# A change to a kernel

A Trainium2 kernel in raw Bass. Each change is traced through the code before it is run; then its result is given, and at the end why.

## The inputs

From the reference program:

~~~python
D_MODEL = 1024
BATCH = 1
SEQ = 128
DEPTH = 1
DEC_BATCH = 1
DEC_SEQ = 512
PAST_LEN = 128
GRID_W = 64
POOL_WIDTH = 512
POOL_GROUPS = 4
POOL_GROUP_DIM = POOL_WIDTH // POOL_GROUPS
POOL_WINDOWS = (2, 4, 8, 16)
N_RET_HEADS = 4
RET_DK = 128
RET_DV = 256
RET_QK_WIDTH = N_RET_HEADS * RET_DK
RET_V_WIDTH = N_RET_HEADS * RET_DV
IN_WIDTH = POOL_WIDTH + 2 * RET_QK_WIDTH + 2 * RET_V_WIDTH
RET_CHUNK = 128
N_BRANCHES = 2
N_EXPERTS = 16
EXPERT_FF = 2816
EC_CAPACITY_FACTOR = 2
ROPE_BASE = 10000.0
EPS = 1e-6
kernel_name = "hybrid_pool_retention_ec_moe_diffusion_step"
_drawn_inputs = setup_inputs
def setup_inputs(seed: int = 0) -> dict:
    key = jax.random.key(seed)
    ks = jax.random.split(key, 26)
    f32 = jnp.float32
    nrm = lambda k, shape, s: jax.random.normal(k, shape, f32) * s
    gamma0 = 1.0 - 2.0 ** (-5.0 - np.arange(N_RET_HEADS, dtype=np.float32))
    decay_init = jnp.asarray(np.log(-np.log(gamma0)).astype(np.float32))
    return {
        "x_prompt": nrm(ks[0], (BATCH, SEQ, D_MODEL), 1.0),
        "x_sample": nrm(ks[1], (DEC_BATCH, DEC_SEQ, D_MODEL), 1.0),
        "c": nrm(ks[2], (DEC_BATCH, D_MODEL), 1.0),
        "state_ret": nrm(ks[3], (DEC_BATCH, DEPTH, 2, N_RET_HEADS, RET_DK, RET_DV), 1.0),
        "c_ctx": nrm(ks[4], (D_MODEL,), 1.0),
        "w_ada": nrm(ks[5], (DEPTH, D_MODEL, 6 * D_MODEL), 0.5 * D_MODEL ** -0.5),
        "b_ada": nrm(ks[6], (DEPTH, 6 * D_MODEL), 0.02),
        "norm1_g": 1.0 + nrm(ks[7], (DEPTH, D_MODEL), 0.02),
        "w_in": nrm(ks[8], (DEPTH, D_MODEL, IN_WIDTH), D_MODEL ** -0.5),
        "w_pool": nrm(ks[9], (DEPTH, POOL_GROUPS, POOL_GROUP_DIM, POOL_GROUP_DIM), POOL_GROUP_DIM ** -0.5),
        "pool_scale": 1.0 + nrm(ks[10], (DEPTH, POOL_WIDTH), 0.02),
        "w_pool_out": nrm(ks[11], (DEPTH, POOL_WIDTH, D_MODEL), POOL_WIDTH ** -0.5),
        "ret_decay": decay_init[None, None, :] + nrm(ks[12], (DEPTH, 2, N_RET_HEADS), 0.05),
        "ret_gn_g": 1.0 + nrm(ks[13], (DEPTH, RET_V_WIDTH), 0.02),
        "w_ret_out": nrm(ks[14], (DEPTH, RET_V_WIDTH, D_MODEL), RET_V_WIDTH ** -0.5),
        "w_branch_gate": nrm(ks[15], (DEPTH, D_MODEL, N_BRANCHES * D_MODEL), D_MODEL ** -0.5),
        "b_branch_gate": nrm(ks[16], (DEPTH, N_BRANCHES * D_MODEL), 0.02),
        "w_out": nrm(ks[17], (DEPTH, D_MODEL, D_MODEL), D_MODEL ** -0.5),
        "norm2_g": 1.0 + nrm(ks[18], (DEPTH, D_MODEL), 0.02),
        "w_router": nrm(ks[19], (DEPTH, D_MODEL, N_EXPERTS), D_MODEL ** -0.5),
        "w_exp_gate": nrm(ks[20], (DEPTH, N_EXPERTS, D_MODEL, EXPERT_FF), D_MODEL ** -0.5),
        "w_exp_up": nrm(ks[21], (DEPTH, N_EXPERTS, D_MODEL, EXPERT_FF), D_MODEL ** -0.5),
        "w_exp_down": nrm(ks[22], (DEPTH, N_EXPERTS, EXPERT_FF, D_MODEL), EXPERT_FF ** -0.5),
        "final_norm_g": 1.0 + nrm(ks[23], (D_MODEL,), 0.02),
    }
def setup_inputs(seed=0):
    import zlib
    import numpy as np
    out = dict(_drawn_inputs(seed))
    spreads = {}
    factors = {'pool_scale': 8.0,
     'ret_gn_g': 8.0,
     'b_branch_gate': 8.0,
     'norm2_g': 8.0,
     'final_norm_g': 2.907}
    for name, (base, spread) in spreads.items():
        noise = np.random.default_rng([zlib.crc32(name.encode()), seed]).standard_normal(out[name].shape)
        drawn = base * np.exp(spread * noise) if base else spread * noise
        out[name] = __import__('jax').numpy.asarray(drawn.astype(out[name].dtype))
    for name, factor in factors.items():
        out[name] = (out[name] * factor).astype(out[name].dtype)
    return out
~~~

## The kernel

This version passes the check below. Parts that the changes do not touch are left out, as marked.

~~~python
import numpy as np
import concourse.bass as bass
from concourse import mybir
from contextlib import ExitStack
F32 = mybir.dt.float32
F32R = mybir.dt.float32r
I32 = mybir.dt.int32
U32 = mybir.dt.uint32
ALU = mybir.AluOpType
ACT = mybir.ActivationFunctionType
AX = mybir.AxisListType
P = 128
D = 1024
# ... lines 14 to 24 left out
NE = 16
# ... lines 26 to 44 left out
Q = P // 4
NX = 3
FC = FH // 4
DC = D // 4
RING = 12
STEPS = 2 * NE
# ... lines 51 to 67 left out
LISTS = Q + NE
# ... lines 69 to 96 left out
    row, col = (tok // GRID_W).astype(np.float32), (tok % GRID_W).astype(np.float32)
# ... lines 98 to 117 left out
SPLITS = [b for b in BLOCKS[WHOLE:] if b[0] != "ada"]
NTH = {b: i + 1 for i, b in enumerate(SPLITS)}
# ... lines 120 to 130 left out
    on = [[("on", h - 1, u)] if h else [] for u in range(3)]
# ... lines 132 to 179 left out
class Plan:
    def __init__(self, units, banks):
        self.at = {u: i for i, (u, _) in enumerate(units)}
        self.engine = [e for _, e in units]
        self.banks = banks
        self.n = len(units)
    def bank(self, u):
# ... lines 187 to 205 left out
def build(nc, x_prompt, x_sample, c, state_ret, c_ctx, w_ada, b_ada, norm1_g, w_in, w_pool, pool_scale,
# ... lines 207 to 209 left out
    with ctx:
        base = 16512
        def at(name, offset, shape, dt=F32):
            return nc.alloc_sbuf_tensor_at(name, shape, dt, offset=base + offset)
# ... lines 214 to 267 left out
        dead = place[0]
        a1_raw = [at(f"a1_raw{i}", o, [P, 2, D]) for i, o in enumerate((A, A + 8192, A + 16384, A + 24576, A + 32768,
                                                                        RT + 8192, RT + 16384, A))]
        aw_hi = [at(f"aw_hi{i}", dead + 16384 * i, [P, WB], F32R)[:] for i in range(2)] + [wt_hi[:, 0, :], wt_hi[:, 1, :]]
        aw_lo = [at(f"aw_lo{i}", dead + 16384 * i + 8192, [P, WB], F32R)[:] for i in range(2)] + [wt_lo[:, 0, :], wt_lo[:, 1, :]]
# ... lines 273 to 282 left out
        pool_a = at("pool_a", dead, [P, 2, 544])
        gtmp = at("gtmp", dead + 4352, [P, 2, HALF])
        rtmp = at("rtmp", dead + 6912, [P, 2, HALF])
        po_tmp = at("po_tmp", dead + 4352, [P, 2, 384])
        g1_b = [at("g1_sample", dead + 22528, [P, D]), at("g1_prompt", dead + 10240, [P, D])]
        gs2_b = [at("gs2_sample", dead + 26624, [P, D]), at("gs2_prompt", dead + 14336, [P, D])]
        adar = at("adar", dead + 25856, [96, P])
        assert dead + 25856 + 512 <= 229344 - base
        ring = [at(f"ring{i}", o, [P, PIECE]) for i, o in enumerate(
            (98304, 110592, 0, 11264, 22528, 62464, 159744, 73728, 147456, 86016, 135168, 122880))]
        lone = {3: at("lone3", A + 51200, [P, 2 * FH]), 7: at("lone7", dead + 11264, [P, 2 * FH])}
        lead = {t: i for i, t in enumerate(t for t in range(FIRST) if t not in lone)}
        def wt(b, wide, extra, out):
            return out[b[1]] if b[0] == "wo" else extra[:] if SLOT[b] == 2 else wide[:, SLOT[b], :]
# ... lines 297 to 303 left out
        r_tmp = [at("r_tmp0", 121856, [P, 512]), at("r_tmp1", dead, [P, 512])]
        x2_sq = at("x2_sq", dead + 7168, [P, D])
        h2_t = at("h2_t", RT + 8192, [P, 2, D])
        h2 = at("h2", RT + 16384, [P, 2, D])
        sh2_b = [at("sh2_sample", dead + 3072, [P, D]), at("sh2_prompt", dead + 18432, [P, D])]
        aff_t = [at("aff_sample", dead + 8192, [LISTS, 2, L_S // 2]), at("aff_prompt", 123904, [NE, 2, L_P])]
        aff = at("aff", 109568, [P, NT, NE])
        back_f, back_v = (at(name, dead + 4608 + 256 * n, [LISTS, C_S]) for n, name in enumerate(("back_f", "back_v")))
        list_tmp = at("list_tmp", dead + 4096, [P, 4 * 2 * NE])
        top_v = at("top_v", dead + 30816, [LISTS, NX * Q])
        top_i = at("top_i", dead + 31200, [LISTS, CAP], U32)
        top_f = at("top_f", dead + 31584, [LISTS, NX * Q])
        x_g, xs_t = at("x_g", dead, [P, NX, DC]), at("xs_t", dead + 3072, [P, NX, KT * Q])
        silu_g, hid = at("silu_g", dead + 6144, [P, NX, FC]), at("hid", dead + 10368, [P, NX, FC])
        hid_t, hid_last = at("hid_t", dead + 14592, [P, FTH, NX * Q]), at("hid_last", dead + 18816, [P, FTH, NX * Q])
        g2_q, out_rows = at("g2_q", dead + 23040, [P, 2, DC]), at("out_rows", dead + 25088, [P, NX, DC])
        idx_all = at("idx_all", dead + 32544, [P, NE, NI], I32)
        gate_all = at("gate_all", dead + 32160, [P, NE, NX])
        gate_cur = at("gate_cur", dead + 32352, [P, NX])
        idx_gather = at("idx_gather", dead + 32384, [P, NI], I32)
        idx_scatter = at("idx_scatter", dead + 32416, [P, NI], I32)
        warm_idx, warm_rows = at("warm_idx", dead + 32448, [16, 1], I32), at("warm_rows", dead + 8192, [16, P])
        fg_b = at("fg_b", A + 36864, [P, D])
# ... lines 327 to 333 stand in the diff
        own_low = at("own_low", A + 60416, [P, 2, FN])
        xu_a, xu_b = at("xu_a", A + 33792, [P, KT // 2, 16, Q // 2]), at("xu_b", 98304 + 11264, [P, KT // 2, 4, Q // 2])
        xs_n = at("xs_n", 171008, [P, NX, KT * Q])
        v_pair, own_sum, v_back = (at(n, dead + 18816 + 1408 * i, [P, 2, FN]) for i, n in enumerate(("v_pair", "own_sum", "v_back")))
        v_both = at("v_both", dead + 29184, [P, FN])
        gate_p = at("gate_p", dead + 30496, [P, FTH, Q // 2])
# ... lines 340 to 349 left out
        bank = [ctx.enter_context(nc.psum_tensor(f"bank{i}", [P, 512], F32)) for i in range(8)]
        ada_ps = bank[7]
        h2_dram = nc.dram_tensor("h2_scratch", (T + Q - C_P, D), F32, kind="Internal").ap()
        acc_dram = nc.dram_tensor("acc_scratch", (T + Q - C_P, D), F32, kind="Internal").ap()
# ... lines 354 to 356 left out
        def sem(name):
            return ctx.enter_context(nc.semaphore(name))
# ... lines 359 to 368 left out
        s_x2, s_fg = sem("s_x2done"), sem("s_fg")
# ... lines 370 to 377 left out
        s_kdec, s_qdec = sem("s_kdec"), sem("s_qdec")
        s_state, s_stdma = sem("s_state"), sem("s_stdma")
        s_mv, s_osq, s_on = sem("s_mv"), sem("s_osq"), sem("s_on")
        s_adar, s_adaw, s_bc = sem("s_adar"), sem("s_adaw"), sem("s_bc")
        s_gmul, s_ghi, s_glo = sem("s_gmul"), sem("s_ghi"), sem("s_glo")
        acc_read["state"], acc_read["product"] = s_state, s_gmul
        s_outr, s_outp = sem("s_outr"), sem("s_outp")
        s_last, s_row, s_rsq, s_rsum, s_rroot, s_rfin = (sem(n) for n in ("s_last", "s_row", "s_rsq", "s_rsum", "s_rroot", "s_rfin"))
        s_pool, s_pooled = sem("s_pool"), sem("s_pooled")
        s_x2in = [sem(f"s_x2in{i}") for i in range(NT)]
        s_mixfree = sem("s_mixfree")
        dve_step, act_step = sem("dve_step"), sem("act_step")
        s_sh2, s_lg = [sem(f"s_sh2{i}") for i in range(2)], sem("s_lg")
        wo_full, wo_read = sem("wo_full"), sem("wo_read")
        s_h2, s_h2w, s_acc = sem("s_h2"), [sem(f"s_h2w{i}") for i in range(NT)], sem("s_acc")
# ... lines 393 to 400 left out
        sums_done, e_comb, e_evict, e_pair, e_up = (sem(n) for n in ("sums_done", "e_comb", "e_evict", "e_pair", "e_up"))
        s_up2, s_upt, x_dve, x_act, s_xn2 = (sem(n) for n in ("s_up2", "s_upt", "x_dve", "x_act", "s_xn2"))
# ... lines 403 to 409 left out
        def scratch_rows(lt):
            r0 = SPARE_END + lt * P if lt < NS else 0
            return slice(r0, r0 + P)
        def w_source(b):
            kind, i = b
            col = {"ada": 0, "u": 0, "v": 1536, "g": 2560, "sr": D, "ro": 0, "sp": 0}
            mat = {"ada": w_ada, "sr": w_branch_gate, "sp": w_branch_gate, "ro": w_ret_out}
            if kind == "a1":
                ks, cs = slice(256 * (i % 4), 256 * (i % 4) + 256), slice(i // 4 * D, i // 4 * D + D)
                return w_ada[0, ks, cs].rearrange("(k p) f -> p k f", p=P), D
            if kind == "qk":
                return w_in[0, 256 * i:256 * (i + 1), 512:512 + D].rearrange("(k p) f -> p k f", p=P), D
            if kind == "po":
                return w_pool_out[0, :, i * 512:(i + 1) * 512].rearrange("(k p) f -> p k f", p=P), 512
            if kind == "wo":
                return w_out[0, 256 * i:256 * (i + 1), :].rearrange("(k p) f -> p k f", p=P), D
# ... lines 426 to 446 left out
        def _(sp):
# ... lines 448 to 470 left out
            for n in range(11, len(BLOCKS)):
# ... lines 472 to 476 left out
                else:
                    sp.wait_ge(w_lo_done, NTH[left])
# ... lines 479 to 485 left out
            def down(slot, i, e, half):
                src = w_exp_down[0, expert_at(e), (1 - half) * FH:(2 - half) * FH, :].rearrange("a (p f) d -> p (a f d)", f=FTH)\
                    [:, DOWN_AT[i] * D:(DOWN_AT[i] + DOWN_N[i]) * D]
                sp.dma_start(ring[slot][:, 0:DOWN_N[i] * D], src).then_inc(e_landed[slot], 16)
# ... lines 490 to 537 left out
            for i in range(4):
                sp.wait_ge(e_used, STEPS * RING - 4 + i + 1)
# ... lines 540 to 549 left out
        def _(pool):
# ... lines 551 to 568 left out
            pool.dma_start(lgam[:].rearrange("p a b -> p (a b)"),
                           ret_decay[0:1].rearrange("a d h -> a (d h)").to_broadcast([P, 2 * H])).then_inc(s_decay, 16)
# ... lines 571 to 612 left out
            for cnd in range(2):
                pool.dma_start(g1_b[cnd].rearrange("p (j q) -> p j q", j=8),
                               ada_row(2, cnd).to_broadcast([P, 8, P])).then_inc(s_bc, 16)
                pool.dma_start(gs2_b[cnd].rearrange("p (j q) -> p j q", j=8),
                               ada_row(4, cnd).to_broadcast([P, 8, P])).then_inc(s_bc, 16)
# ... lines 618 to 656 left out
            def load_sh2(cnd):
                pool.dma_start(sh2_b[cnd].rearrange("p (j q) -> p j q", j=8),
                               ada_row(3, cnd).to_broadcast([P, 8, P])).then_inc(s_sh2[cnd], 16)
# ... lines 660 to 681 left out
            def prompt_slots(c):
                return slice(c * Q, c * Q + C_P)
# ... lines 684 to 703 left out
            for cnd in range(2):
                for q in range(4):
                    pool.dma_start(g2_q[q * Q:(q + 1) * Q, cnd, :].rearrange("p (j q) -> p j q", j=2),
                                   ada_row(5, cnd)[:, 2 * q:2 * q + 2, :].to_broadcast([Q, 2, P])).then_inc(s_g2, 16)
# ... lines 708 to 731 left out
                pool.wait_ge(s_hold, 2 * e + 2)
                hold()
                scatter()
# ... lines 735 to 749 stand in the diff
            for j, x in enumerate(ROW_ORDER):
                if j == 0:
                    pool.wait_ge(s_outp, 16)
                else:
                    pool.wait_ge(s_out, 16 * NS)
                pool.wait_ge(s_rfin, j + 1)
                rows, idx = (ys_rows, idx_last[:, x:x + 1]) if x < 2 else (yp_rows, idx_all[:, NE - 1, x:x + 1])
                pool.indirect_dma_start(rows, bass.IndirectOffsetOnAxis(idx, 0), out_rows[:, x, :], None).then_inc(s_outr, 16)
        def qk_t(kind, lt, tr):
            src = tr(("t", kind, lt))
            dst = (q_t if kind == "q" else k_t)[:, :, lt * P:(lt + 1) * P]
            nc.scalar.activation(dst, src[:, :].rearrange("p (a b) -> p a b", a=H), ACT.Copy).then_inc(tr_read["act"], 1)
        def on_t(h, u, tr):
# ... lines 763 to 765 left out
            nc.scalar.activation(dst, src, ACT.Copy).then_inc(tr_read["act"], 1)
        @block.scalar
        def _(act):
# ... lines 769 to 774 left out
            def split(nth):
                if nth > len(SPLITS):
                    return
                b = SPLITS[nth - 1]
                act.wait_ge(*landed(INDEX[b]))
                if b == ("v", 0):
                    act.wait_ge(qk_used, 2)
                elif b == ("v", 1):
                    act.wait_ge(s_rope, 2 * NT)
                elif b == ("v", 2):
                    act.wait_ge(qk_used, 1)
                elif b[0] != "wo":
                    act.wait_ge(acc_full, LAST_UNIT[USED_BEFORE[b]])
                else:
                    act.wait_ge(acc_full, LAST_UNIT[SPLITS[min(nth - SPLIT_T, NTH["po", 1]) - 1]])
                nc.scalar.activation(hi_of(b), raw(INDEX[b]), ACT.Copy).then_inc(w_hi_done, 1)
            def acc(u):
                act.wait_ge(acc_full, ACC.full(u))
                return bank[ACC.bank(u)]
            def tr(u):
                act.wait_ge(tr_full, TR.full(u))
                return bank[TR.bank(u)]
            def decay_steps():
# ... lines 798 to 801 left out
                nc.scalar.activation(cdec[:], lgam[:], ACT.Exp, scale=float(P)).then_inc(s_tab, 1)
            def decay_tables():
                act.wait_ge(s_pow, 16)
                act.wait_ge(acc_full, ACC.full(("k", NT - 1)))
                for h in range(H):
                    nc.scalar.activation(qfp[:, h, :], pows[:, 2, :], ACT.Exp, scale=lgam[:, 0, h:h + 1]).then_inc(s_tab, 1)
                    nc.scalar.activation(qbp[:, h, :], pows[:, 3, :], ACT.Exp, scale=lgam[:, 1, h:h + 1]).then_inc(s_tab, 1)
# ... lines 809 to 818 left out
            def square(lt):
# ... lines 820 to 824 left out
                nc.scalar.activation(small[:, 16 + lt:17 + lt], small[:, lt:lt + 1], ACT.Sqrt, bias=small[:, 46:47],
                                     scale=1.0 / D).then_inc(s_sqrt, 1)
            def a1_out(c):
                nc.scalar.activation(a1_row[:, c, :], acc(("a1", c))[:, :], ACT.Copy).then_inc(acc_read["act"], 1)
            def qk_split(i, kk):
# ... lines 830 to 832 left out
                nc.scalar.activation(aw_hi[i][:, cs], raw(8 + i)[:, cs], ACT.Copy).then_inc(wq_hi_done, 1)
            def h_hi(u):
                k, lo, hi, n = H_UNITS[u]
                act.wait_ge(s_htmp, n)
                nc.scalar.activation(act_hi[:, k, lo:hi], xn_t[:, k, lo:hi], ACT.Copy).then_inc(s_hhi, 1)
# ... lines 838 to 846 left out
            nc.scalar.activation(cols[:, 16:N_VEC], tr(("vec", 1, 0))[:, 0:N_VEC - 16], ACT.Copy).then_inc(tr_read["act"], 1)
# ... lines 848 to 888 left out
            def v_out(i, lt):
                nc.scalar.activation(v_n[:, i % 2, lt, :], acc(("v", i, lt))[:, 0:DV], ACT.Copy).then_inc(acc_read["act"], 1)
            def o_out(h, u):
# ... lines 892 to 895 left out
                nc.scalar.activation(o_raw[:, 2 * u:2 * u + n, :], src, ACT.Copy).then_inc(acc_read["act"], 1)
# ... lines 897 to 923 left out
            for b in MAIN:
                kind, i = b
                if kind == "sp" and i == 0:
                    for z in range(8):
                        act.wait_ge(s_gmul, 16 + z + 1)
                        g, f = z // 2, z % 2
                        nc.scalar.activation(py_hi[:, g, f * HALF:(f + 1) * HALF], rtmp[:, z % 2, :], ACT.Copy)\
                          .then_inc(s_ghi, 1)
                split(NTH[b] + 1)
                for cc in range(4 if kind == "po" else 2):
                    for f in range(2):
                        if kind == "g" and i == 1 and cc == 0 and f == 1:
                            nc.scalar.activation(adar[:], tr(("ada", 0, 0))[0:96, 0:P], ACT.Copy).then_inc(tr_read["act"], 1)
# ... lines 937 to 939 left out
                            nc.scalar.activation(small[:, 60:61], small[:, 24:25], ACT.Copy).then_inc(s_adar, 1)
                        if kind == "g" and i == 1 and cc == 1 and f == 0:
                            on_t(H - 1, 2, tr)
                        span = slice(f * HALF, (f + 1) * HALF)
                        if kind == "g":
# ... lines 945 to 950 left out
                            nc.scalar.activation(ret_hi[:, ct, span], rtmp[:, q % 2, :], ACT.Copy).then_inc(s_ghi, 1)
                            q += 1
                        elif kind == "u":
                            ct = 2 * i + cc
                            src = acc((kind, i, cc, f))[:, 0:HALF]
                            nc.scalar.activation(pooled[:, ct, span], src, ACT.Copy).then_inc(acc_read["act"], 1)
# ... lines 957 to 961 left out
                            dst, b0 = (mix, 8) if kind == "sr" else (sig_p, 0)
                            nc.scalar.activation(dst[:, ct, span], src, ACT.Sigmoid, bias=bbg[:, b0 + ct:b0 + ct + 1])\
                              .then_inc(acc_read["act"], 1)
# ... lines 965 to 977 stand in the diff
                tick(nc.scalar.activation(x2_sq[:], x2[:, X2_POS[lt], :], ACT.Square, accum_out=small[:, lt:lt + 1]))
                nc.scalar.activation(small[:, 16 + lt:17 + lt], small[:, lt:lt + 1], ACT.Sqrt, bias=small[:, 46:47],
                                     scale=1.0 / D).then_inc(s_sqrt, 1)
            def h2_to_t(i):
                if i >= 2:
                    act.wait_ge(s_lg, i - 1)
                for j in range(2):
                    src = tr(("h2", ORDER[i], j))
                    nc.scalar.activation(h2_t[:, i % 2, j * 512:(j + 1) * 512], src[:, :], ACT.Copy)\
# ... lines 987 to 990 left out
            def aff_to_t(i, n):
                src = tr(("af", i, 0))
                rows = NE if i else LISTS
                nc.scalar.activation(aff_t[i][:, 0, :], src[0:rows, 0:n], ACT.Copy).then_inc(tr_read["act"], 1)
# ... lines 995 to 1008 left out
            def unit_copies(e, src):
                x0, x1 = (src[:, x, :].rearrange("p (i k t) -> p i k t", k=2, t=Q) for x in range(2))
                own = src[:, 2, :].rearrange("p (i k t) -> p i k t", k=2, t=Q)
                lo, hi = slice(0, Q // 2), slice(Q // 2, Q)
                nc.scalar.activation(unit(V1)[:, :, lo], x0[:, :, 0, lo], ACT.Copy)
                nc.scalar.activation(unit(V1)[:, :, hi], x1[:, :, 1, hi], ACT.Copy, scale=-1.0)
                nc.scalar.activation(unit(V2)[:, :, lo], x1[:, :, 1, lo], ACT.Copy)
                nc.scalar.activation(unit(V2)[:, :, hi], x0[:, :, 0, hi], ACT.Copy, scale=-1.0)
                nc.scalar.activation(unit(R11)[:, :, hi], own[:, :, 0, lo], ACT.Copy)
                nc.scalar.activation(unit(R12)[:, :, lo], own[:, :, 0, lo], ACT.Copy)
                nc.scalar.activation(unit(R22)[:, :, hi], own[:, :, 1, lo], ACT.Copy)
                nc.scalar.activation(unit(R21)[:, :, lo], own[:, :, 1, lo], ACT.Copy).then_inc(x_act, 1 if e is None else 2)
            def evictions(r):
                n = 10 * r
                act.wait_ge(e_used, RING * r + RING + FIRST + POS["g", 3] + 1)
                act.wait_ge(e_comb, r + 1)
                act.wait_ge(e_hid, NX * r + NX)
                nc.scalar.activation(v_both[:], bank[4][:, 0:FN], ACT.Copy).then_inc(e_evict, 1)
                nc.scalar.activation(own_low[:, 0, :], bank[0][:, FN:FC], ACT.Copy, scale=low).then_inc(e_evict, 1)
                nc.scalar.activation(own_low[:, 1, :], bank[0][:, 0:FN], ACT.Copy, scale=low).then_inc(e_evict, 1)
                nc.scalar.activation(v_back[:, 0, :], bank[2][:, FN:FC], ACT.Copy).then_inc(e_evict, 1)
                nc.scalar.activation(v_back[:, 1, :], bank[2][:, 0:FN], ACT.Copy).then_inc(e_evict, 1)
                nc.scalar.activation(silu_g[:, 2, :], bank[0][:, 0:FC], ACT.Copy).then_inc(e_evict, 1)
                act.wait_ge(e_evict, n + 6)
                act.wait_ge(e_pair, 7 * r + 2)
                for c in range(4):
                    rows = slice(c * Q, c * Q + Q // 2)
                    nc.scalar.activation(silu_g[rows, 2, :], bank[1][rows, 0:FC], ACT.Copy).then_inc(e_evict, 1)
            def silu(r):
                act.wait_ge(e_pair, 7 * r + 6)
                nc.scalar.activation(silu_g[:, 0:2, :], silu_g[:, 0:2, :], ACT.Silu).then_inc(e_silu, 1)
                act.wait_ge(e_comb, r + 2)
                nc.scalar.activation(gate_p[:], gate_p[:], ACT.Silu).then_inc(e_silu, 1)
            def up_copy(r):
                act.wait_ge(e_used, RING * r + RING + FIRST + RING)
                nc.scalar.activation(silu_g[:, 2, :], bank[UP_BANK[2]][:, 0:FC], ACT.Copy).then_inc(s_up2, 1)
            def even_step(e):
# ... lines 1046 to 1050 left out
                nc.scalar.activation(xs_t[:, 0:2, :], xs_n[:, 0:2, :], ACT.Copy)
                half = xs_n[:, 2, :].rearrange("p (k t) -> p k t", t=Q)[:, :, 0:Q // 2]
                for j in range(2):
                    ins = nc.scalar.activation(xs_t[:, 2, :].rearrange("p (k t) -> p k t", t=Q)[:, :, j * Q // 2:(j + 1) * Q // 2],
                                               half, ACT.Copy)
# ... lines 1056 to 1063 left out
            for x in range(NX):
                nc.scalar.activation(silu_g[:, x, :], bank[x][:, 0:FC], ACT.Silu).then_inc(e_silu if x < 2 else e_comb, 1)
            with act.Fori(0, NE - 1) as e:
                even_step(e)
                odd_step(e)
            evictions(STEPS - 2)
# ... lines 1070 to 1075 stand in the diff
                act.wait_ge(s_fin[lt], 16)
                nc.scalar.activation(y_sq[:], y_tile[:, lt, :], ACT.Square, accum_out=small[:, lt:lt + 1])\
                  .then_inc(act_step, 1)
                act.wait_ge(act_step, NT + j + 1)
                nc.scalar.activation(small[:, 16 + lt:17 + lt], small[:, lt:lt + 1], ACT.Sqrt, bias=small[:, 46:47],
                                     scale=1.0 / D).then_inc(s_sqrt, 1)
            def row_square(j):
                x = ROW_ORDER[j]
                act.wait_ge(s_row, j + 1)
                nc.scalar.activation(hid[:, x, 0:DC], out_rows[:, x, :], ACT.Square,
# ... lines 1086 to 1092 stand in the diff
                y_root(j)
            row_square(0)
            for j in range(1, NX):
                row_square(j)
                row_root(j - 1)
            row_root(NX - 1)
        @block.vector
        def _(dve):
# ... lines 1101 to 1105 left out
            def split(nth):
                if nth > len(SPLITS):
                    return
                b = SPLITS[nth - 1]
                dve.wait_ge(w_hi_done, nth)
                nc.vector.tensor_tensor(lo_of(b), raw(INDEX[b]), hi_of(b).bitcast(F32), ALU.subtract).then_inc(w_lo_done, 1)
            def acc(u):
                dve.wait_ge(acc_full, ACC.full(u))
                return bank[ACC.bank(u)]
            def tr(u):
                dve.wait_ge(tr_full, TR.full(u))
                return bank[TR.bank(u)]
# ... lines 1118 to 1143 left out
            def qk_split(i, kk):
                dve.wait_ge(wq_hi_done, 2 * i + kk + 1)
                cs = slice(kk * D, (kk + 1) * D)
# ... lines 1147 to 1169 left out
            nc.vector.tensor_tensor(ada_t[:, 0:8, :], ada_ps[:, A1_SH:A1_SH + 16].rearrange("p (a b) -> p a b", b=2),
                                    bada[:, 0:8].unsqueeze(2).to_broadcast([P, 8, 2]), ALU.add).then_inc(s_ada0, 1)
            def scale(i, src, landed):
# ... lines 1173 to 1307 left out
            tick(nc.vector.tensor_tensor(ada_t[:, 16:48, :], ada_ps[:, 32:96].rearrange("p (a b) -> p a b", b=2),
                                         bada[:, 16:48].unsqueeze(2).to_broadcast([P, 32, 2]), ALU.add))
            nc.vector.scalar_tensor_tensor(out=ada_t[:, 32:40, :], in0=ada_t[:, 32:40, :], scalar=1.0,
                                           in1=n2g.unsqueeze(2).to_broadcast([P, KT, 2]), op0=ALU.add, op1=ALU.mult)\
              .then_inc(s_ada, 1)
            z = 0
            for b in MAIN:
                kind, i = b
                if kind == "sp" and i == 0:
                    for g in range(4):
                        for f in range(2):
                            span = slice(f * HALF, (f + 1) * HALF)
# ... lines 1320 to 1328 left out
                split(NTH[b] + 1)
                for cc in range(4 if kind == "po" else 2):
                    for f in range(2):
                        span = slice(f * HALF, (f + 1) * HALF)
# ... lines 1333 to 1351 left out
                        elif kind == "po":
                            ct = 4 * i + cc
                            span = slice(*PO_SPAN[f])
# ... lines 1355 to 1360 left out
                                dve.wait_ge(acc_read["dve"], DVE_READ_RO)
                            nc.vector.tensor_tensor(po_tmp[:, z % 2, 0:n], src, sig_p[:, ct, span], ALU.mult)\
                              .then_inc(acc_read["dve"], 1)
                            dve.wait_ge(acc_read["dve"], DVE_READ[kind, i, cc, f])
# ... lines 1365 to 1374 stand in the diff
                cnd = int(lt == NS)
                dve.wait_ge(s_x2in[lt], 16)
                for c in range(2):
                    n = 2 * i + c
                    cs = slice(c * 512, (c + 1) * 512)
# ... lines 1380 to 1382 left out
                    nc.vector.tensor_tensor(r_tmp[c][:], bank[WO_BANKS[i % 3][c]][:, :], g1_b[cnd][:, cs], ALU.mult)\
# ... lines 1384 to 1386 left out
            def second_norm(i):
# ... lines 1388 to 1396 left out
                for c in range(2):
                    cs = slice(c * 512, (c + 1) * 512)
# ... lines 1399 to 1402 left out
            def softmax(group, lo, n):
                dve.wait_ge(s_lg, 1 if group == 0 else NT)
                lg = bank[LG_BANK[lo]][:, lo * NE:(lo + n) * NE].rearrange("p (a b) -> p a b", a=n)
                rows = aff[:, lo:lo + n, :]
                a, b = small[:, 48 + lo:48 + lo + n], small[:, 40 + lo:40 + lo + n]
                tick(nc.vector.reduce_max(a, lg, AX.X))
                nc.vector.tensor_tensor(rows, lg, a.unsqueeze(2).to_broadcast([P, n, NE]), ALU.subtract).then_inc(s_rmax, 1)
                dve.wait_ge(s_rexp, group + 1)
                tick(nc.vector.reduce_sum(a, rows, AX.X))
                tick(nc.vector.reciprocal(b, a))
                nc.vector.tensor_tensor(rows, rows, b.unsqueeze(2).to_broadcast([P, n, NE]), ALU.mult).then_inc(s_aff, 1)
            def top_k(group, cap, c0):
                dve.wait_ge(tr_read["act"], TR_ACT["af", group, 0])
                src = 0
                for r in range(cap // 8):
                    o = slice(c0 + 8 * r, c0 + 8 * r + 8)
                    cur = aff_t[group][:, src, :]
                    rows = slice(0, NE if group else LISTS)
                    tick(nc.vector.max(top_v[rows, o], cur))
                    if group == 0 and r + 1 == cap // 8:
                        nc.vector.tensor_copy(back_v[:], top_v[:, 0:C_S][:, ::-1]).then_inc(s_topp, 1)
                    nc.vector.max_index(top_i[rows, o], top_v[rows, o], cur).then_inc(s_top, 1)
                    if r + 1 < cap // 8:
                        tick(nc.vector.match_replace(out=aff_t[group][:, 1 - src, :], in_to_replace=top_v[rows, o],
# ... lines 1427 to 1491 left out
            def unit_sums(src, n):
# ... lines 1493 to 1499 left out
                ins.then_inc(x_dve, n)
# ... lines 1501 to 1521 left out
            def combine(r):
# ... lines 1523 to 1549 left out
                nc.vector.tensor_tensor(gate_p[:], turned[:, :, 0:Q // 2], turned[:, :, Q // 2:], ALU.add).then_inc(e_comb, 1)
            def hidden(r, out):
                for x in range(2):
# ... lines 1553 to 1555 left out
                    nc.vector.tensor_tensor(hid[:, x, :], silu_g[:, x, :], bank[UP_BANK[x]][:, 0:FC], ALU.mult).then_inc(e_mul, 1)
# ... lines 1557 to 1565 left out
                nc.vector.tensor_tensor(out[:, :, 2 * Q:].rearrange("p f (j t) -> p f j t", j=2),
                                        turned.rearrange("p f (j t) -> p f j t", j=2),
                                        gate_p[:].unsqueeze(2).to_broadcast([P, FTH, 2, Q // 2]), ALU.mult).then_inc(e_hid, 1)
# ... lines 1569 to 1588 left out
            def products(i):
                for x in range(NX):
                    dve.wait_ge(e_silu if x < 2 else e_comb, x % 2 + 1)
                    nc.vector.tensor_tensor(hid[:, x, :], silu_g[:, x, :], bank[UP_BANK[x]][:, 0:FC], ALU.mult).then_inc(e_mul, 1)
# ... lines 1593 to 1607 left out
            def rows_second(e):
                nc.vector.tensor_copy(idx_scatter[:].unsqueeze(1), idx_all[:, expert_at(e), :]).then_inc(e_idx, 1)
                for x in range(NX):
                    scaled(hid[:, x, 0:DC], x).then_inc(e_out, 1)
                for x in range(NX):
                    dve.wait_ge(e_out, 2 * NX * e + NX + x + 1)
                    nc.vector.tensor_tensor(out_rows[:, x, :], out_rows[:, x, :], hid[:, x, 0:DC], ALU.add).then_inc(e_rows, 1)
# ... lines 1615 to 1651 left out
            step_sums(STEPS - 2)
            down_done(STEPS - 2)
            rows_first(NE - 1)
            combine(STEPS - 2)
            hidden(STEPS - 2, hid_last)
            def y_scale(j):
# ... lines 1658 to 1660 left out
                nc.vector.scalar_tensor_tensor(out=y_tile[:, lt, :], in0=y_tile[:, lt, :], scalar=small[:, 24 + lt:25 + lt],
                                               in1=fg_b[:], op0=ALU.mult, op1=ALU.mult).then_inc(s_y, 1)
            def row_sum(j):
                x = ROW_ORDER[j]
                dve.wait_ge(s_last, j + 1)
                nc.vector.scalar_tensor_tensor(out=hid[:, x, 0:DC], in0=bank[x][:, 0:DC], scalar=gate_cur[:, x:x + 1],
                                               in1=g2_q[:, x // 2, :], op0=ALU.mult, op1=ALU.mult).then_inc(e_out, 1)
                dve.wait_ge(e_rows, NX * (NE - 1) + x + 1)
                dve.wait_ge(e_out, done + NX + j + 1)
                nc.vector.tensor_tensor(out_rows[:, x, :], out_rows[:, x, :], hid[:, x, 0:DC], ALU.add).then_inc(s_row, 1)
            def row_scale(j):
                x = ROW_ORDER[j]
                dve.wait_ge(s_rroot, j + 1)
# ... lines 1674 to 1685 stand in the diff
                row_sum(j)
            for j in range(NX):
                row_scale(j)
        @block.tensor
        def _(pe):
            mm = nc.tensor.matmul
            def acc(u):
# ... lines 1693 to 1695 left out
                return bank[ACC.bank(u)]
            def tr(u):
# ... lines 1698 to 1700 left out
                return bank[TR.bank(u)]
# ... lines 1702 to 1704 left out
            def ada(b):
# ... lines 1706 to 1709 left out
                for a in range(2):
                    for q in range(4):
                        k = 4 * a + q
                        ins = mm(o[q * Q:(q + 1) * Q, 0:256], scond[:, k, :], w[:, k, :], start=a == 0, stop=a == 1)
# ... lines 1714 to 1716 left out
            def ada_channels(b):
                pe.wait_ge(acc_read["act"], ACT_READ["ada", b, 0])
                for j in range(2):
                    c0 = 32 + 2 * (2 * b + j - 16)
                    ins = mm(ada_ps[:, c0:c0 + 2], ada_row_sb[:, b % 2, j * P:(j + 1) * P], ident[:, P + 4:P + 6],
# ... lines 1722 to 1724 left out
            def three(out, pairs, count):
                i = 0
                for a, b in pairs:
                    ins = mm(out, a, b, start=i == 0, stop=i == count - 1)
                    i += 1
                return ins
            def v_unit(i, lt):
                b = ("v", i)
                pe.wait_ge(w_lo_done, NTH[b])
# ... lines 1734 to 1736 left out
                sl = slice(lt * P, (lt + 1) * P)
# ... lines 1738 to 1740 left out
            def by_channels(b, hi, lo, kts, width):
                pe.wait_ge(w_lo_done, NTH[b])
# ... lines 1743 to 2032 left out
            for j in range(4):
                pe.wait_ge(w_lo_done, NTH["wo", j])
# ... lines 2035 to 2101 left out
            def gate(r, i, slot):
                w = ring[slot][:, 0:2 * FH].rearrange("p (k c n f) -> p k c n f", k=2, c=4, n=2)
                for u, b, o, k, n in OWN_AT:
                    for c in range(4):
                        mm(bank[b][c * Q:(c + 1) * Q, o:o + FN], unit(u)[:, i, :], w[:, k, c, n, :],
                           start=i == 0 and o == 0, stop=i == KT // 2 - 1, skip_group_check=True)
                for j in range(N_SUM):
# ... lines 2109 to 2111 left out
                    for c in range(4):
                        ins = mm(bank[b][c * Q:(c + 1) * Q, o:o + FN], unit(j)[:, i, :], sums[:, (N_SUM * i + j) % SUM_SLOTS, c, :],
                                 start=i == 0 and j % 2 == 0, stop=i == KT // 2 - 1, skip_group_check=True)
                ins.then_inc(e_used, 1)
            def up(i, slot):
                w = ring[slot][:, 0:2 * FH].rearrange("p (k f) -> p k f", f=FH)
                for x in range(NX) if i else reversed(range(NX)):
                    for kk in range(2):
                        k = 2 * i + kk
                        for c in range(4):
                            ins = mm(bank[UP_BANK[x]][c * Q:(c + 1) * Q, 0:FC], xs_t[:, x, k * Q:(k + 1) * Q],
# ... lines 2123 to 2132 left out
            with pe.Fori(0, STEPS - 1) as r:
                for t in range(RING):
                    slot = (LEAD + t) % RING
                    kind, i = STEP[t]
                    if t == 0:
                        pe.wait_ge(x_dve, r + 1)
                        pe.wait_ge(x_act, r + 1)
                        pe.wait_ge(e_silu, 2 * r + 2)
                        pe.wait_ge(e_comb, r + 1)
# ... lines 2142 to 2153 left out
            def row_sums(j):
                x = ROW_ORDER[j]
                pe.wait_ge(s_rsq, j + 1)
                mm(bank[UP_BANK[x]][:, 0:1], same_row[:], small[:, 5 + x:6 + x], start=True, stop=True).then_inc(s_rsum, 1)
            def down_last(x, i):
                slot = LEAD + i
                w = ring[slot][:, 0:DOWN_N[i] * D].rearrange("p (f d) -> p f d", d=D)
                for j in range(DOWN_N[i]):
                    f = DOWN_AT[i] + j
                    for c in range(4):
# ... lines 2164 to 2169 stand in the diff
                    if i == 0:
                        pe.wait_ge(e_hid, NX * (STEPS - 1) + x + 1)
                    down_last(x, i)
            pe.wait_ge(e_landed[LEAD + 3], 16 * STEPS)
            for x in ROW_ORDER:
                down_last(x, 3).then_inc(s_last, 1)
# ... lines 2176 to 2189 left out
LAST_UNIT = {b: max(ACC.full(u) for u in ACC.at if u[:2] == b and len(u) > 2) for b in SPLITS if b[0] != "wo"}
# ... lines 2191 to 2202 left out
_INS = ["x_prompt", "x_sample", "c", "state_ret", "c_ctx", "w_ada", "b_ada", "norm1_g", "w_in", "w_pool", "pool_scale",
        "w_pool_out", "ret_decay", "ret_gn_g", "w_ret_out", "w_branch_gate", "b_branch_gate", "w_out", "norm2_g",
        "w_router", "w_exp_gate", "w_exp_up", "w_exp_down", "final_norm_g"]
_OUTS = [(1, L_P, D), (1, L_S, D), (1, 1, 2, H, DK, DV)]
# ... lines 2207 to 2222 left out
~~~

## The check

Each version is built for the chip and then run in the instruction-level simulator with its race detector on. The run must end, and the outputs must be finite and agree with the reference within bounds. A version can fail by a data race, a semaphore race, a deadlock, NaN or inf, wrong values, a read of memory that it has not written, or a refusal by the build. The simulator fills memory that was never written with NaN and refuses most reads of bytes that still belong to an earlier tile.

## Change 1, to the kernel above

~~~diff
--- before.py
+++ after.py
@@ -327,7 +327,7 @@
         assert dead + 32928 <= 229344 - base, dead
         y_tile = at("y_tile", A + 40960, [P, NT, D])
         y_sq = at("y_sq", dead + 6144, [P, D])
-        fg_q = at("fg_q", dead + 28160, [P, DC])
+        fg_q = at("fg_q", 172032, [P, DC])
         same_row = at("same_row", dead + 31232, [P, P])
         idx_last = at("idx_last", dead + 32480, [P, 2], I32)
         sums = at("sums", A + 37888, [P, SUM_SLOTS, 4, FN])
@@ -735,15 +735,15 @@
             with pool.Fori(0, NE - 1) as e:
                 expert(e)
             pool.wait_ge(e_xt, 2 * NE)
+            pool.wait_ge(x_dve, 2 * NE - 1)
+            for q in range(4):
+                pool.dma_start(fg_q[q * Q:(q + 1) * Q, :],
+                               final_norm_g.rearrange("(a n) -> a n", a=4)[q:q + 1, :].to_broadcast([Q, DC])).then_inc(s_fg, 16)
             pool.wait_ge(s_acc, 16 * (NT - STORED) + 16 * NI * (NE - 1))
             for x in range(NX):
                 pool.indirect_dma_start(x_g[:, x, :], None, acc_rows, bass.IndirectOffsetOnAxis(idx_all[:, NE - 1, x:x + 1], 0))\
                     .then_inc(e_gath, 16)
             pool.wait_ge(e_comb, STEPS)
-            pool.dma_start(fg_b[:], final_norm_g.rearrange("(a n) -> a n", a=1).to_broadcast([P, D])).then_inc(s_fg, 16)
-            for q in range(4):
-                pool.dma_start(fg_q[q * Q:(q + 1) * Q, :],
-                               final_norm_g.rearrange("(a n) -> a n", a=4)[q:q + 1, :].to_broadcast([Q, DC])).then_inc(s_fg, 16)
             pool.wait_ge(e_landed[LEAD], 16 * STEPS)
             for lt in Y_ORDER:
                 pool.dma_start(y_tile[:, lt, :], acc_dram[scratch_rows(lt), :]).then_inc(s_fin[lt], 16)
@@ -965,13 +965,15 @@
                         elif kind == "po":
                             ct = 4 * i + cc
                             z = 2 * ct + f
+                            if z == 14:
+                                split(NTH["wo", 1])
                             act.wait_ge(s_gmul, 24 + z + 1)
                             n = PO_SPAN[f][1] - PO_SPAN[f][0]
                             nc.scalar.activation(merged[:, slice(*PO_POS[f]), 0, ct, :],
                                                  po_tmp[:, z % 2, 0:n].rearrange("p (t q) -> p t q", q=P), ACT.Copy)\
                               .then_inc(s_ghi, 1)
-            for i in range(1, 4):
-                split(NTH["wo", i])
+            split(NTH["wo", 2])
+            split(NTH["wo", 3])
             def norm_root(i):
                 lt = ORDER[i]
                 act.wait_ge(s_x2, 2 * i + 2)
@@ -1070,6 +1072,10 @@
             silu(STEPS - 2)
             up_copy(STEPS - 2)
             nc.scalar.activation(small[:, 60:61], small[:, 46:47], ACT.Sqrt).then_inc(s_sqrt, 1)
+            act.wait_ge(e_comb, STEPS)
+            act.wait_ge(s_rsum, 1)
+            nc.scalar.activation(fg_b[:, 0:512], bank[3][:, :], ACT.Copy)
+            nc.scalar.activation(fg_b[:, 512:D], bank[4][:, :], ACT.Copy).then_inc(s_fg, 1)
             act.wait_ge(e_hid, NX * STEPS)
             def y_root(j):
                 lt = Y_ORDER[j]
@@ -1086,7 +1092,7 @@
                                      accum_out=small[:, 5 + x:6 + x]).then_inc(s_rsq, 1)
             def row_root(j):
                 x = ROW_ORDER[j]
-                act.wait_ge(s_rsum, j + 1)
+                act.wait_ge(s_rsum, j + 2)
                 nc.scalar.activation(small[:, 8 + x:9 + x], bank[UP_BANK[x]][:, 0:1], ACT.Sqrt, bias=small[:, 46:47],
                                      scale=1.0 / D).then_inc(s_rroot, 1)
             for j in range(NT):
@@ -1365,10 +1371,11 @@
                             nc.vector.tensor_tensor(po_tmp[:, z % 2, 0:n], po_tmp[:, z % 2, 0:n], mix[:, ct, span], ALU.add)\
                               .then_inc(s_gmul, 1)
                             z += 1
+            split(NTH["wo", 1])
             dve.wait_ge(s_glo, z)
             nc.vector.tensor_copy(small[:, 61:62], kpow[:, 0:1]).then_inc(s_mixfree, 1)
-            for i in range(1, 4):
-                split(NTH["wo", i])
+            split(NTH["wo", 2])
+            split(NTH["wo", 3])
             dve.wait_ge(s_bc, 64)
             def residual(i):
                 lt = ORDER[i]
@@ -1674,12 +1681,12 @@
                 tick(nc.vector.reciprocal(small[:, 11 + x:12 + x], small[:, 8 + x:9 + x]))
                 nc.vector.scalar_tensor_tensor(out=out_rows[:, x, :], in0=out_rows[:, x, :], scalar=small[:, 11 + x:12 + x],
                                                in1=fg_q[:], op0=ALU.mult, op1=ALU.mult).then_inc(s_rfin, 1)
-            dve.wait_ge(s_fg, 16 * 5)
             dve.wait_ge(e_gath, 16 * NI * (NE - 1) + 32 + 16 * NX)
             for x in range(NX):
                 dve.wait_ge(e_out, done + x + 1)
                 nc.vector.tensor_tensor(out_rows[:, x, :], out_rows[:, x, :], x_g[:, x, :], ALU.add).then_inc(e_rows, 1)
             dve.wait_ge(e_hid, NX * STEPS)
+            dve.wait_ge(s_fg, 16 * 4 + 1)
             for j in range(NT):
                 y_scale(j)
             for j in range(NX):
@@ -2164,6 +2171,12 @@
                         ins = mm(bank[x][c * Q:(c + 1) * Q, 0:DC], hid_last[:, f, x * Q:(x + 1) * Q],
                                  w[:, j, c * DC:(c + 1) * DC], start=f == 0, stop=f == FTH - 1)
                 return ins
+            pe.wait_ge(s_fg, 16 * 4)
+            pe.wait_ge(e_comb, STEPS)
+            for q in range(4):
+                rows = slice(q * Q, (q + 1) * Q)
+                ins = mm(bank[3 + q // 2][:, q % 2 * DC:(q % 2 + 1) * DC], same_row[rows, :], fg_q[rows, :], start=True, stop=True)
+            ins.then_inc(s_rsum, 1)
             for i in range(3):
                 pe.wait_ge(e_landed[LEAD + i], 16 * STEPS)
                 for x in range(NX):
~~~

### Trace

1. The diff, in order:
 - `fg_q` moves from `dead + 28160` to 172032, 1024 bytes.
 - Pool: the four `fg_q` DMAs (`s_fg`, +16 each) move ahead of the last gather, behind `e_xt >= 32` and a new `x_dve >= 31`. The `fg_b` DMA goes.
 - ACT: `split(NTH["wo", 1])` moves in front of the po copy of z = 14 (`w_hi_done`).
 - ACT: two copies, bank 3 and bank 4 into `fg_b`, `s_fg` +1. `row_root` now waits `s_rsum >= j + 2`.
 - DVE: `split(NTH["wo", 1])` moves ahead of the `s_glo` wait. The `s_fg` wait changes from 80 to 65 and moves behind `e_hid`.
 - PE: four matmuls, `same_row` by `fg_q`, into banks 3 and 4, `s_rsum` +1.

2. Bytes of `fg_q`. 172032 to 173056. `xs_n` is at 171008 with 3 * 256 * 4 = 3072 bytes, ending at 174080, so `fg_q` lies exactly on `xs_n[:, 1, :]`. The ring piece at 159744 is up to 3072 * 4 = 12288 bytes and ends at 172032, where `fg_q` begins. The move therefore aliases only `xs_n` among the printed buffers nearby.

3. Are all readers of `xs_n` done before the DMA? Readers are the ACT copies to `xs_t` (`xs_t[:, 0:2, :], xs_n[:, 0:2, :]`), and `unit_copies` and `unit_sums` when given `xs_n` as source. PE waits `x_dve >= r + 1` for r = 0 (1), 15 (16) and 30 (31), so 31 is the last sums count and `x_dve >= 2 * NE - 1` covers the DVE reader. The increments of `e_xt` are left out. The existing wait for 32 is two per expert for 16 experts, which fits counting the turned copies. ACT is strict FIFO, so an increment on its last copy covers the earlier ones. The ACT side thus rests on unprinted lines, and no printed line contradicts it.

4. Arithmetic of the matmuls. `same_row` serves `row_sums`, where each of 128 output rows takes the sum of four partials at partitions t, t + 32, t + 64, t + 96. This means ones where p % 32 = m % 32. With `same_row[rows, :]` only partitions 32q to 32q + 31 contribute, so output m gets `fg_q[32q + m % 32, n]`, the gain column 256q + n. q = 0 writes bank 3 columns 0:256, q = 1 bank 3 columns 256:512, and q = 2, 3 the same in bank 4. ACT copies bank 3 to `fg_b[:, 0:512]` and bank 4 to `fg_b[:, 512:D]`. The values match the old broadcast; all operands are F32, and each sum has one nonzero term.

5. Operands. Stationary is [32, 128], moving [32, 256], both starting at partition 0, 32, 64 or 96 in agreement. Output is [128, 256], 1024 bytes in one 2 KiB bank. Each matmul uses `start=True`. The second clears the bits of bank 3, but not its data, and nothing accumulates there, so columns 0:256 stay.

6. Does the K = 32 form add a hazard? q = 0 and q = 1 sit on different row groups and write the same bank 3 over all quadrants. The Trainium skill's PSUM page says two TensorE writes from different row tiles into one bank and quadrant can collide. That was measured for row tiles of one tiling mode. Here every output spans 128 columns with a 32-row contraction, and no semaphore separates the four. Whether the simulator models this overlap within the PE queue cannot be read from the code. The queue itself keeps matmuls in program order. This remains the open risk.

7. Are banks 3 and 4 free? Tail `down_last` uses banks 0 to 2. `evictions(STEPS - 2)` reads bank 4 into `v_both`, before `combine(STEPS - 2)` finishes; PE waits `e_comb >= 32`, the increment after `gate_p` is written. `silu(r)` waits the same `e_comb` r + 2 = 32. Where `turned` in `hidden` lies is left out. If it were in bank 3 or 4, DVE could still be reading it, but nothing printed shows that.

8. Who wrote `same_row`? It occupies `dead + 31232` to 31744, above `gate_p`, which ends at 30496 + 11 * 16 * 4 = 31200. The writer line is left out. `row_sums` already reads it and prints only an `s_rsq` wait; the new read comes earlier in the tail, still after the whole expert loop.

9. `fg_b` with A = 0 (ring pieces at 0, 11264, 22528 end at 33792, where `xu_a` begins): 36864 to 40960. It overlaps `xu_a` (33792 to 37888) and `sums` (from 37888), both read by PE gates. ACT waits `s_rsum >= 1`, set by a PE instruction after the loop, and PE completes in order. DVE's sums writes precede its last `e_comb`. `y_tile` starts at 40960. No overlap hazard is left.

10. Semaphores. `s_fg`: DMAs give 64; ACT gives the 65th only after `s_rsum`, which follows PE's wait for 64. PE's 64 cannot be met early, and DVE's 65 needs all. `s_rsum`: first +1 from the broadcast, then rows at 2, 3, 4. `row_root(0)` waits 2, `row_root(2)` waits 4. ACT's wait for 1 cannot be met by `row_sums`, which needs `s_rsq` from later ACT code.

11. Cycle check in the tail. PE needs `s_fg` 64 (Pool, needing `e_xt` 32 and `x_dve` 31, both from earlier work) and `e_comb` 32 (DVE, after ACT `evictions`). ACT has issued `silu` and `up_copy` before blocking on `s_rsum`. DVE's `hidden` needs those and PE's up matmuls, which lie ahead of the downs of the tail and need nothing from the blocked ACT code. Pool's later gather needs `s_acc`, not `s_fg`. DVE reaches 65 after `e_hid`, and neither PE nor ACT waits for DVE beyond it ahead of ACT's copies into `fg_b`. No cycle.

12. `fg_q` and `fg_b` readers on DVE. `row_scale` and `y_scale` come after the wait for 65, so removing the earlier 80 wait exposes nothing: the intervening adds read `out_rows` and `x_g` only.

13. The wo split. At z = 14 ACT waits for `acc_full` up to at most the last unit of ("po", 1), z = 15. DVE can process z = 14 and 15 while ACT is held: the two `po_tmp` slots need copies 12 and 13, already issued. So PE is not starved. ACT's split order stays wo 0, 1, 2, 3, and DVE's matches, so `w_hi_done` and `w_lo_done` counts hold. DVE's low half now may run before the last `s_glo`; the wo addresses are left out, so an alias with `po_tmp` cannot be excluded. That would be a race, but none is shown.

14. Weighing. No printed line gives a certain failure; counts, values and order close. The riskiest new accesses are the four 32-row matmuls into banks 3 and 4, closed against other engines by `pe.wait_ge(e_comb, STEPS)` and `act.wait_ge(s_rsum, 1)`, and `fg_q` on `xs_n`, closed by `e_xt` and `x_dve`. A data race through a row-tile overlap or an unseen alias is the main alternative. The forecast is that the version passes.

Verdict before the run: it passes the check (chance of passing: 68 in 100).

### Result

The version failed with a data race.

~~~text
PsumBankConflict: PSUM bank conflict (core 0): PE WRITE(bank3) and the earlier PE WRITE(bank3) both use PSUM bank 3, partitions 0-31, and nothing orders them: the earlier instruction is PE instruction #15718 and engine PE is only synchronized with PE instructions through #15621. PSUM collision: two Tensor Engine matmuls from different row tiles (stationary operands at SBUF partitions 0 and 32, tiling mode 32x128) write the same PSUM bank quadrant (partitions 0-127 and 0-127) without ordering. The PE array runs different row tiles of one tiling mode concurrently; on trn2 this is NRT error 1004 (PSUM_COLLISION) at 4 or more fp32 columns per matmul and silently wrong sums at 1-2 columns.
Prior Instruction I-7835 :  PE Matmult wait:S[e_comb]>=32 out=[dt.float32@bank3_set:[[512, 128], [1, 256]]] in=[dt.float32@fg_q_185_set:[[256, 32], [1, 256]], dt.float32@same_row_186_set:[[128, 32], [1, 128]]] start_tensor_calc=True stop_tensor_calc=True tile_size=(32, 128) tile_position=(0, 0) 
Current Instruction I-7836 :  PE Matmult out=[dt.float32@bank3_set+256:[[512, 128], [1, 256]]] in=[dt.float32@fg_q_185_set+8192:[[256, 32], [1, 256]], dt.float32@same_row_186_set+4096:[[128, 32], [1, 128]]] start_tensor_calc=True stop_tensor_calc=True tile_size=(32, 128) tile_position=(32, 0) 
~~~

## Trying a fix

Step 6 found it: I-7835 is q = 0 at tile (0, 0), I-7836 is q = 1 at (32, 0), both in bank 3. Bank 4 repeats this for q = 2 and 3. A completion wait between writes keeps both banks and the layout.

~~~diff
--- before.py
+++ after.py
@@ -1074,5 +1074,5 @@
             nc.scalar.activation(small[:, 60:61], small[:, 46:47], ACT.Sqrt).then_inc(s_sqrt, 1)
             act.wait_ge(e_comb, STEPS)
-            act.wait_ge(s_rsum, 1)
+            act.wait_ge(s_rsum, 4)
             nc.scalar.activation(fg_b[:, 0:512], bank[3][:, :], ACT.Copy)
             nc.scalar.activation(fg_b[:, 512:D], bank[4][:, :], ACT.Copy).then_inc(s_fg, 1)
@@ -1093,5 +1093,5 @@
             def row_root(j):
                 x = ROW_ORDER[j]
-                act.wait_ge(s_rsum, j + 2)
+                act.wait_ge(s_rsum, j + 5)
                 nc.scalar.activation(small[:, 8 + x:9 + x], bank[UP_BANK[x]][:, 0:1], ACT.Sqrt, bias=small[:, 46:47],
                                      scale=1.0 / D).then_inc(s_rroot, 1)
@@ -2176,6 +2176,8 @@
             for q in range(4):
                 rows = slice(q * Q, (q + 1) * Q)
-                ins = mm(bank[3 + q // 2][:, q % 2 * DC:(q % 2 + 1) * DC], same_row[rows, :], fg_q[rows, :], start=True, stop=True)
-            ins.then_inc(s_rsum, 1)
+                if q:
+                    pe.wait_ge(s_rsum, q)
+                mm(bank[3 + q // 2][:, q % 2 * DC:(q % 2 + 1) * DC], same_row[rows, :], fg_q[rows, :], start=True, stop=True)\
+                  .then_inc(s_rsum, 1)
             for i in range(3):
                 pe.wait_ge(e_landed[LEAD + i], 16 * STEPS)
~~~

Each later matmul waits for the preceding one's own increment, so neither bank has overlapping row tiles. The four gain matmuls give 4; ACT waits for that, and the row sums raise it to 5, 6 and 7, matching `j + 5`. PE's waits need only earlier PE work, so they add no cycle. What remains is a fault the stop hid: an unseen reader of bank 4, or the tail's aliases and values. That risk is moderate. Chance of passing: 85 in 100.

The patched version stopped with an error in the simulator.

~~~text
RuntimeError: Attempt to update semaphore #128 s_fg but it's being used by a software dma
~~~

### A second try, on top of the first

The run shows the first fault gone: no bank conflict is reported, and ACT waits `s_rsum >= 4` before this increment, so all four gain matmuls completed. A fault of change 1 that the conflict hid now shows. `s_fg` receives the four `fg_q` DMAs from `pool.dma_start`, which are software DMAs, and the second `fg_b` copy adds 1 to it from ACT. A semaphore of a software DMA accepts no engine update. The repair has to carry the ACT signal on a compute semaphore and leave 64 on `s_fg`. `e_evict` is one: `evictions` adds 6 + 4 = 10 from ACT for each r, starting at `n = 10 * r`, so after r = 30 it stands at 310. The copy makes it 311. DVE needs both waits, since `row_scale` reads `fg_q` and `y_scale` reads `fg_b`.

~~~diff
--- before.py
+++ after.py
@@ -1076,5 +1076,5 @@
             act.wait_ge(s_rsum, 4)
             nc.scalar.activation(fg_b[:, 0:512], bank[3][:, :], ACT.Copy)
-            nc.scalar.activation(fg_b[:, 512:D], bank[4][:, :], ACT.Copy).then_inc(s_fg, 1)
+            nc.scalar.activation(fg_b[:, 512:D], bank[4][:, :], ACT.Copy).then_inc(e_evict, 1)
             act.wait_ge(e_hid, NX * STEPS)
             def y_root(j):
@@ -1687,5 +1687,6 @@
                 nc.vector.tensor_tensor(out_rows[:, x, :], out_rows[:, x, :], x_g[:, x, :], ALU.add).then_inc(e_rows, 1)
             dve.wait_ge(e_hid, NX * STEPS)
-            dve.wait_ge(s_fg, 16 * 4 + 1)
+            dve.wait_ge(s_fg, 16 * 4)
+            dve.wait_ge(e_evict, 10 * (STEPS - 1) + 1)
             for j in range(NT):
                 y_scale(j)
~~~

`s_fg` is now raised by DMAs alone. `e_evict` reaches 311 only with the second copy, behind the 310 earlier ACT increments, so an older wait for at most 310 stays safe. ACT reaches that copy without DVE's final waits, so no cycle forms. A left-out increment of `e_evict` would shift 311, but the printed `n + 6` fits the count. The tail's values and aliases remain the moderate risk. Chance of passing: 86 in 100.

The patched version passed the check.

The pass confirms both repairs together. The waits cure the bank fault and order slightly more than needed: q = 2 also waits for q = 1, which writes another bank. `s_fg` is left to the DMAs, and the count 311, which left-out increments of `e_evict` could have shifted, was reached without a reported race. The second try says that DVE needs both waits, which is too strong: the 311th increment already follows PE's `pe.wait_ge(s_fg, 16 * 4)` through the gain matmuls and ACT's copies, so DVE's own wait for 64 adds no order. The rest of change 1 stays. The patched version was not run on a chip.

## Why change 1 failed

The rule that decides the first fault stands in the Trainium skill's PSUM page: two TensorE writes from different row tiles of one tiling mode must not meet unordered in one bank and quadrant. Disjoint columns do not help. Before the change `fg_b` was filled by a DMA, and these four matmuls did not exist.

A chip would be harmed too: the page reports error 1004 at 4 or more fp32 columns, and each matmul here writes 256. This version was not run on a chip.

The first fault hid a second. The simulator refuses an engine's increment on a semaphore that a software DMA uses, and the skill's DMA page says to dedicate one semaphore to DMA. Before the change only Pool's DMAs raised `s_fg`, to 80. The ACT copy that took over part of their work also took over their semaphore. It has to signal on a semaphore that no software DMA uses.

The trace in hindsight. Step 6 named the right hazard and then left it as "the open risk". It noted that the rule "was measured for row tiles of one tiling mode" as though that weakened the case. All four matmuls contract 32 rows into 128 columns, so they are exactly that mode. It also leaned on "The queue itself keeps matmuls in program order", although the page warns of this collision within TensorE. `rows`, `bank[3 + q // 2]` and the absence of a wait settle it before any run.

Step 14 then closed these accesses only "against other engines", with waits that order nothing between q = 0 and q = 1. Its sentence "No printed line gives a certain failure; counts, values and order close" is false: the printed matmul lines give the failure, and their order does not close. Step 5 checked start flags and bank size but not this rule.

Step 10 added up `s_fg` correctly, 64 from the DMAs and a 65th from ACT, and did not ask whether the two kinds of producer may share it. The `pool.dma_start` lines and ACT's `.then_inc(s_fg, 1)` were both in the diff.

Step 9 took A = 0 from ring offsets; no printed line gives A. The overlaps of `fg_b` with `xu_a` and `sums` hold for any A, since all are placed relative to A; only its claim that no other overlap is left rests on the assumption. Step 13 raised a possible alias of the earlier wo split with `po_tmp`. The patched version keeps that split and passes, so the check found no such race.

To carry over. When a change adds matmuls that contract fewer than 128 rows, note each one's start partition and output bank. Two different row tiles of one tiling mode writing one bank and quadrant need an order between them, even for disjoint columns and on the one TensorE queue. When an engine instruction takes over work from a DMA, list who increments the semaphore as well as the total: a software DMA's semaphore must not also be raised by an engine.
